# A change to a kernel

A Trainium2 kernel in raw Bass for eight cores. Each change is traced through the code before it is run; then its result is given, and at the end why.

## The inputs

From the reference program:

~~~python
D_MODEL = 2048
BATCH = 4
SEQ = 2048
DEPTH = 1
DEC_BATCH = 128
DEC_SEQ = 8
D_MIX = D_MODEL
D_A = (3 * D_MIX) // 8
D_B = (3 * D_MIX) // 8
D_X = D_MIX - D_A - D_B
H_A = 4
HD_A = D_A // H_A
CHUNK_A = 128
H_B = 4
DV_B = D_B // H_B
DK_B = DV_B // 2
D_BK = H_B * DK_B
GATE_RANK = 16
GATE_TAU = 16.0
CHUNK_B = 64
H_X = 4
HD_X = D_X // H_X
N_MEM = 256
EPS = 1e-6
IN_WIDTHS = (D_A, D_A, D_A, D_BK, D_BK, D_B, GATE_RANK, D_B, D_X, D_X)
D_IN = sum(IN_WIDTHS)
def setup_inputs(seed: int = 0) -> dict:
    key = jax.random.key(seed)
    ks = jax.random.split(key, 20)
    f32 = jnp.float32
    nrm = lambda k, s: jax.random.normal(k, s, f32)
    return {
        "x_prompt": nrm(ks[0], (BATCH, SEQ, D_MODEL)),
        "x_sample": nrm(ks[1], (DEC_BATCH, DEC_SEQ, D_MODEL)),
        "mem_prompt": nrm(ks[2], (BATCH, N_MEM, D_MODEL)),
        "state_gla": nrm(ks[3], (DEPTH, DEC_BATCH, H_B, DK_B, DV_B)),
        "cache_mem_k": nrm(ks[4], (DEPTH, DEC_BATCH, N_MEM, H_X, HD_X)),
        "cache_mem_v": nrm(ks[5], (DEPTH, DEC_BATCH, N_MEM, H_X, HD_X)),
        "norm_w": 1.0 + 0.02 * nrm(ks[6], (DEPTH, D_MODEL)),
        "w_in": nrm(ks[7], (DEPTH, D_MODEL, D_IN)) * D_MODEL ** -0.5,
        "a_vnorm_w": 1.0 + 0.02 * nrm(ks[8], (DEPTH, D_A)),
        "a_ws": nrm(ks[9], (DEPTH, H_A, CHUNK_A, CHUNK_A)) * CHUNK_A ** -0.5,
        "a_bs": 0.02 * nrm(ks[10], (DEPTH, H_A, CHUNK_A)),
        "b_wa": nrm(ks[11], (DEPTH, GATE_RANK, D_BK)) * GATE_RANK ** -0.5,
        "b_ba": 0.02 * nrm(ks[12], (DEPTH, D_BK)),
        "b_onorm_w": 1.0 + 0.02 * nrm(ks[13], (DEPTH, DV_B)),
        "mem_norm_w": 1.0 + 0.02 * nrm(ks[14], (DEPTH, D_MODEL)),
        "w_mem_kv": nrm(ks[15], (DEPTH, D_MODEL, 2 * D_X)) * D_MODEL ** -0.5,
        "w_out": nrm(ks[16], (DEPTH, D_MIX, D_MODEL)) * D_MIX ** -0.5,
        "final_norm_w": 1.0 + 0.02 * nrm(ks[17], (D_MODEL,)),
    }
~~~

## The kernel

This version passes the check below. Parts that the changes do not touch are left out, as marked.

~~~python
import numpy as np
from contextlib import ExitStack
import concourse.bass as bass
import concourse.mybir as mybir
from concourse.bass_utils import run_bass_kernel_spmd
F32 = mybir.dt.float32
BF16 = mybir.dt.bfloat16
AF = mybir.ActivationFunctionType
ALU = mybir.AluOpType
AX = mybir.AxisListType
D = 2048
DIN = 5648
# ... lines 13 to 23 left out
SLABS = {"k": ("in", C_BK, 384, 0, None), "q": ("in", C_BQ, 384, 1, ("M_mm", 15)), "v0": ("in", C_BV, 384, 2, ("M_mm", 15)),
# ... lines 25 to 54 left out
    def at(self, name, *key):
        return 1 if self.known is None else self.known.noted[(name,) + key]
# ... lines 57 to 64 left out
def program(book):
    nc = bass.Bass("TRN2", target_bir_lowering=False)
    up, at, last = book.up, book.at, book.last
    dr = {}
    def din(name, shape):
        dr[name] = nc.dram_tensor(name, list(shape), F32, kind="ExternalInput").ap()
    def dout(name, shape):
        dr[name] = nc.dram_tensor(name, list(shape), F32, kind="ExternalOutput").ap()
    din("xp", [1024, D]); din("xpre", [1024, D]); din("xs", [128, D]); din("mem", [256, D])
    din("s0", [16, 384, 192]); din("ckT", [16, 512, 256]); din("cv", [16, 256, 512])
    din("normw", [128, 16]); din("memw", [128, 16]); din("w_in", [D, DIN]); din("a_vnorm_w", [1, 768])
    din("wsT", [128, 4, 128]); din("wsTs", [128, 4, 128]); din("biasT", [128, 6, 128]); din("biasS", [128, 6, 128])
    din("bwa", [17, 384]); din("b_onorm_w", [1, 192])
    din("w_mem_kv", [D, 1024]); din("w_out", [D, D]); din("final_norm_w", [1, D])
    dout("yp", [1024, D]); dout("ys", [128, D]); dout("mkT", [512, 256]); dout("mv", [256, 512])
    dout("sp", [384, 192]); dout("ss", [16, 384, 192]); dout("cvs", [128, 768])
# ... lines 81 to 83 left out
    with ExitStack() as es:
        S = Sems(nc, es)
        base = (nc.sbuf_base + 31) // 32 * 32
        place = {"at": base}
        def sb(name, shape, dt):
            n = int(np.prod(shape[1:])) * (4 if dt == F32 else 2)
            t = nc.alloc_sbuf_tensor_at(name, list(shape), dt, offset=place["at"])
            place["at"] += (n + 31) // 32 * 32
            assert place["at"] <= nc.sbuf_usable_end, name
            return t
        def area(start):
            place["at"] = start
        P = [es.enter_context(nc.psum_tensor(f"P{i}", [128, 512], F32)) for i in range(6)]
# ... lines 97 to 121 left out
        amx = sb("amx", [128, 12, 4], F32); anb = sb("anb", [128, 12, 4], F32); asm = sb("asm", [128, 12, 4], F32); ars = sb("ars", [128, 12, 4], F32)
        gend = sb("gend", [128, 4], F32)
        dec = sb("dec", [128, 3, 24], F32)
        H0 = place["at"]
        ident_f = sb("ident_f", [128, 128], F32)
        area(H0)
        hT = sb("hT", [128, 16, NT], BF16)
        BR0 = place["at"]
        branchT = sb("branchT", [128, 16, NT], BF16)
        W0 = place["at"]
        W = [sb(f"W{i}", [128, 16, 384], BF16) for i in range(4)]
        K0 = place["at"]
        area(BR0)
        preT = sb("preT", [128, 16, 1024], BF16)
        ex_p = [sb(f"ex_p{i}", [128, 512], F32) for i in range(2)]
        area(BR0)
        M = sb("M", [128, 16, 384], BF16)
        hmT = sb("hmT", [128, 16, 256], BF16)
        kob_p = sb("kob_p", [128, 8, 384], BF16)
        area(W0 + 12288)
        x_tok = sb("x_tok", [128, 8, D], BF16)
        ws_f = sb("ws_f", [128, 4, 128], F32)
        wss_f = sb("wss_f", [128, 4, 128], F32)
        area(K0)
        xf = [sb(f"xf{i}", [128, D], F32) for i in range(3)]
        xsb = [sb(f"xsb{i}", [128, D], BF16) for i in range(2)]
        rT = sb("rT", [17, NT], F32)
        gte = [sb(f"gte{i}", [128, 512], F32) for i in range(2)]
        gtl = [sb(f"gtl{i}", [128, 512], F32) for i in range(2)]
# ... lines 151 to 156 stand in the diff
        area(K0)
        kin = sb("kin", [128, 6, NT], BF16)
        kout = sb("kout", [128, 3, NT], BF16)
        qin = sb("qin", [128, 3, NT], BF16)
        L1 = place["at"]
        area(G0)
        vb = sb("vb", [128, 9, 768], BF16)
        L2 = place["at"]
        qxT = sb("qxT", [128, 4, NT], BF16)
        L3 = place["at"]
        ob = sb("ob", [128, 768], BF16)
        Psf = sb("Psf", [128, 256], F32)
        Psn = sb("Psn", [128, 256], BF16)
        area(L1)
        mxsb = [sb("mxsb0", [128, D], BF16)]
        mxf0 = sb("mxf0", [128, D], F32)
        assert place["at"] <= G0
        area(L2)
        mxf1 = sb("mxf1", [128, D], F32)
        area(BR0 + 12288 + 8192 + 6144)
        mxsb.append(sb("mxsb1", [128, D], BF16))
        area(L1)
        S0f = [sb(f"S0f{i}", [128, 3, 192], F32) for i in range(3)]
        obs = sb("obs", [128, 768], BF16)
        area(BR0)
        S0b = [sb(f"S0b{i}", [128, 6, 192], BF16) for i in range(2)]
        Qp = [sb(f"Qp{i}", [128, 3, 128], BF16) for i in range(2)]
        Vp = [sb(f"Vp{i}", [128, 768], BF16) for i in range(2)]
        sTs = sb("sTs", [128, 4, 128], BF16)
# ... lines 186 to 214 left out
        xres = [sb(f"xres{i}", [128, D], F32) for i in range(2)]
# ... lines 216 to 218 left out
        ysl = [sb(f"ysl{i}", [128, D], F32) for i in range(2)]
        wf_b = sb("wf_b", [128, D], F32)
# ... lines 221 to 226 left out
        def pe_program(pe):
# ... lines 228 to 255 left out
            def rows_tr(i):
                pe.wait_ge(S["xsb"], at("xsb", i))
                for half in range(2):
                    free(f"T{half}")
                    for k in range(8):
                        src = x_tok[:, i, :] if i < 8 else xsb[i % 2][:] if i < 17 else mxsb[i - 17][:]
                        kk = half * 8 + k
                        ins = pe.transpose(out=T[half][:, k * 128:(k + 1) * 128], in_=src[:, kk * 128:(kk + 1) * 128], identity=ident[:])
                    ins.then_inc(S["xtr"], up("xtr", i, half))
                    held[f"T{half}"] = ("hT", i, half)
            def decay(g, b):
                t0, n = (PB if g == "p" else TB)[b]
                hi = 4 * b + 3 if g == "p" else (8 + 3 * b + 2)
                pe.wait_ge(S["hT"], at("hT", hi, 1))
                br = take(("r", g, b))
                for k in range(16):
                    ins = pe.matmul(P[br][0:16, 0:n], lhsT=rw[:, k, :], rhs=(preT if g == "p" else hT)[:, k, t0:t0 + n], start=(k == 0), stop=(k == 15))
                ins.then_inc(S["r_mm"], up("r_mm", g, b))
                held[br] = ("rT", g, b)
            def z(g, b):
                t0, n = (PB if g == "p" else TB)[b]
                pe.wait_ge(S["rT"], at("rT", g, b))
                for c in range(3):
                    bz = take(("z", g, b, c))
                    pe.matmul(P[bz][:, 0:n], lhsT=bwa[0:17, c * 128:(c + 1) * 128], rhs=rT[0:17, t0:t0 + n], start=True,
                              stop=True).then_inc(S["z_mm"], up("z_mm", g, b, c))
                    held[bz] = ("sp", g, b, c)
            def keys(g, b, c, w):
                t0, n = (PB if g == "p" else TB)[b]
                bk = take(("k", g, b, c))
                feat(bk, 128, preT if g == "p" else hT, t0, n, w, c * 128, "k_mm", g, b, c)
                held[bk] = ("kout", g, b, c)
            def gate(name, c, b):
                sl, c0 = GATES[name][c]
                t0, n = TB[b]
                w = slab(sl) if b == 0 else W[SLABS[sl][3]]
                bg = take((name, c, b))
                feat(bg, 128, hT, t0, n, w, c0, "g_mm", name, c, b)
                held[bg] = ("gu", c, b) if name == "au" else ("sg", name, c, b)
            def fill(items):
                for name, c, b in items:
                    gate(name, c, b)
            pe.wait_ge(S["cst"], at("cst", "ident"))
            for i in range(4):
                rows_tr(i)
            pe.wait_ge(S["w_r"], at("w_r"))
# ... lines 302 to 334 stand in the diff
                for t in range(8):
# ... lines 336 to 344 stand in the diff
                keys("m", b, c, wk)
            w = slab("q")
            for c, b in main_blocks():
                t0, n = TB[b]
                bq = take(("q", b, c))
                feat(bq, 128, hT, t0, n, w, c * 128, "q_mm", b, c)
                held[bq] = ("qin", b, c)
            wv = [slab("v0"), slab("v1")]
            pe.wait_ge(S["Ma"], at("Ma", 14))
            pe.wait_ge(S["Md"], at("Md", 15))
            sA, sB = take("SA"), take("SB")
            for h in range(4):
                for c, r0, rn in PIECES[h]:
                    dst = P[sB][r0:r0 + rn, 0:192] if c == 2 else P[sA][r0:r0 + rn, c * 192:(c + 1) * 192]
                    for k in range(16):
                        ins = pe.matmul(dst, lhsT=M[:, k, c * 128 + r0:c * 128 + r0 + rn], rhs=wv[h // 2][:, k, (h % 2) * 192:(h % 2 + 1) * 192],
                                        start=(k == 0), stop=(k == 15))
            ins.then_inc(S["S_mm"], up("S_mm"))
            held[sA] = held[sB] = ("Sst", -1)
            for half in range(2):
                for t in (8, 0, 1, 2, 3, 4, 5, 6, 7):
                    b = take(("v", half, t))
                    tok(b, hT, tile_of(t), wv[half], 0, 384, "v_mm", half, t)
                    held[b] = ("vb", half, t)
            for i in (17, 18):
                rows_tr(i)
            pe.wait_ge(S["hT"], at("hT", 18, 1))
            w = slab("kv0")
# ... lines 373 to 408 left out
            def out_tr(ci):
                free("T0")
                pe.wait_ge(S["ob"], at("ob", ci, 3))
                src = obs if ci == 8 else ob
                for k in range(6):
                    ins = pe.transpose(out=T[0][:, k * 128:(k + 1) * 128], in_=src[:, k * 128:(k + 1) * 128], identity=ident[:])
# ... lines 415 to 576 left out
                        f0 = half * 384 + c * 128
                        parts = [(f0, 128, f0 // 192)] if f0 // 192 == (f0 + 127) // 192 else [(f0, 64, f0 // 192), (f0 + 64, 64, (f0 + 64) // 192)]
                        for f, m, h in parts:
                            ins = pe.matmul(P[b][f - f0:f - f0 + m, c * 128:(c + 1) * 128], lhsT=vnb[t % 2][:, f:f + m], rhs=Wm[:, h, :],
                                            start=True, stop=True)
                    ins.then_inc(S["mx_mm"], up("mx_mm", t, half))
                    held[b] = ("mg", t, half)
            for t in range(9):
                for half in range(2):
                    b = take(("av", t, half))
                    tok(b, hT, tile_of(t), wa[half], 0, 384, "av_mm", t, half)
                    held[b] = ("vnf", half) if t == 8 else ("vn", t, half)
                if t >= 1:
                    mix(t - 1)
            def y(t, q):
                b = take(("y", t, q))
                for k in range(16):
                    ins = pe.matmul(P[b][:, 0:512], lhsT=branchT[:, k, t * 128:(t + 1) * 128], rhs=wo[q][:, k, :], start=(k == 0), stop=(k == 15))
                ins.then_inc(S["y_mm"], up("y_mm", t, q))
                held[b] = ("y", t, q)
            for t in range(9):
                pe.wait_ge(S["mg"], at("mg", t, 1))
                for q in range(4):
                    if t == 0:
                        pe.wait_ge(S[f"wo{q}"], at(f"wo{q}"))
                    y(t, q)
                    if t == 0 and q == 0:
                        mix(8)
        def act_program(act):
# ... lines 606 to 614 stand in the diff
                    act.wait_ge(S["exq"], at("exq", 2, 2))
                act.activation(out=out, in_=src[:], func=AF.Square, accum_out=nss[:, i:i + 1]).then_inc(S["ss"], up("ss", i))
            zs = [("p", b, c) for b in range(2) for c in range(3)] + [("m", b, c) for b in range(3) for c in range(3)]
            def r_copy(g, b):
                t0, n = (PB if g == "p" else TB)[b]
                act.wait_ge(S["r_mm"], at("r_mm", g, b))
                if g == "p" and b == 0:
                    act.wait_ge(S["cst"], at("cst", "rT"))
                if g == "m":
                    act.wait_ge(S["z_mm"], at("z_mm", "p", 1, 2))
                act.copy(out=rT[0:16, t0:t0 + n], in_=P[bank_of["r", g, b]][0:16, 0:n]).then_inc(S["rT"], up("rT", g, b))
            def softplus(g, b):
                n = (PB if g == "p" else TB)[b][1]
                for c in range(3):
                    i = zs.index((g, b, c))
                    act.wait_ge(S["zc"], at("zc", g, b, c))
                    act.activation(out=gte[i % 2][:, 0:n], in_=gte[i % 2][:, 0:n], func=AF.Exp, scale=-1.0).then_inc(S["gte"], up("gte", g, b, c))
                    act.wait_ge(S["gte"], at("gte", g, b, c))
                    if i >= 2:
                        act.wait_ge(S["G"], at("G", *zs[i - 2]))
                    act.activation(out=gtl[i % 2][:, 0:n], in_=gte[i % 2][:, 0:n], func=AF.Ln, bias=1.0).then_inc(S["gtl"], up("gtl", g, b, c))
            def prefix_decay(b, c):
                j = 3 * b + c
                act.wait_ge(S["gend"], at("gend"))
                if j >= 2:
                    act.wait_ge(S["kout"], at("kout", "p", *divmod(j - 2, 3)))
                act.activation(out=ex_p[j % 2][:], in_=G_p[:, c, b * 512:(b + 1) * 512], func=AF.Exp, scale=-1.0 / 16,
                               bias=gend[:, c:c + 1]).then_inc(S["ex_p"], up("ex_p", b, c))
            def kob_prefix(c):
                act.wait_ge(S["kp_tr"], at("kp_tr", c))
                act.copy(out=kob_p[:, :, c * 128:(c + 1) * 128], in_=T[c % 2][:].rearrange("p (t d) -> p t d", t=8)).then_inc(S["kob_p"], up("kob_p", c))
            def m_scale(k):
                act.wait_ge(S["M_mm"], at("M_mm", k))
                act.activation(out=M[:, k, :], in_=P[bank_of["M", k]][:, 0:384], func=AF.Copy, scale=normw[:, k:k + 1]).then_inc(S["Ma"], up("Ma", k))
            def silu(name, c, b):
                t0, n = TB[b]
                act.wait_ge(S["g_mm"], at("g_mm", name, c, b))
                act.activation(out=branchT[:, GATE_K[name] + c, t0:t0 + n], in_=P[bank_of[name, c, b]][:, 0:n], func=AF.Silu
                               ).then_inc(S["sg"], up("sg", name, c, b))
# ... lines 654 to 684 stand in the diff
            act.activation(out=dec[:, :, 0:8], in_=G[:, :, 127:1024:128], func=AF.Exp, scale=1.0 / 16).then_inc(S["dec"], up("dec", "p"))
            act.activation(out=dec[:, :, 8:24], in_=G[:, :, 1031:1152:8], func=AF.Exp, scale=1.0 / 16).then_inc(S["dec"], up("dec", "s"))
            for j, (c, b) in enumerate(main_blocks()):
                t0, n = TB[b]
                if j >= 2:
                    act.wait_ge(S["kout"], at("kout", "m", *main_blocks()[j - 2][::-1]))
                else:
                    act.wait_ge(S["kob_p"], at("kob_p", 2))
                act.activation(out=ex["exg"][j % 2][:], in_=G[:, c, t0:t0 + n], func=AF.Exp, scale=-1.0 / 16).then_inc(S["exk"], up("exk", b, c))
                act.wait_ge(S["ce"], at("ce", b, c))
                act.activation(out=ex["ce"][j % 2][:], in_=ex["ce"][j % 2][:], func=AF.Exp, scale=1.0 / 16).then_inc(S["exe"], up("exe", b, c))
            for j, (c, b) in enumerate(main_blocks()):
                t0, n = TB[b]
                i = (j + 1) % 2
                if j >= 2:
                    act.wait_ge(S["qin"], at("qin", *main_blocks()[j - 2][::-1]))
                else:
                    act.wait_ge(S["kout"], at("kout", "m", *main_blocks()[7 + j][::-1]))
                act.activation(out=ex["exg"][i][:], in_=G[:, c, t0:t0 + n], func=AF.Exp, scale=1.0 / 16).then_inc(S["exq"], up("exq", b, c))
            act.wait_ge(S["exq"], at("exq", 2, 2))
            for half in range(2):
                for j, t in enumerate((8, 0, 1, 2, 3, 4, 5, 6, 7)):
                    act.wait_ge(S["v_mm"], at("v_mm", half, t))
                    act.copy(out=vb[:, t, half * 384:(half + 1) * 384], in_=P[bank_of["v", half, t]][:, 0:384]).then_inc(S["vb"], up("vb", half, t))
                    if half == 1 and j in (4, 6):
                        square(17 + (j - 4) // 2)
            for j in range(8):
                what = ("k", j) if j < 4 else ("v", (j - 4) // 2, j % 2)
                act.wait_ge(S["kv_mm"], at("kv_mm", *what))
                if j >= 2:
                    act.wait_ge(S[f"kvo{j % 2}"], at(f"kvo{j % 2}", j - 2))
                else:
                    act.wait_ge(S["xsb"], at("xsb", 18))
                act.copy(out=kst[j % 2][:], in_=P[bank_of[("kvk", j) if j < 4 else ("kvv", (j - 4) // 2, j % 2)]][:, 0:256]).then_inc(S["kst"], up("kst", j))
            for c in range(4):
                for b in range(3):
                    t0, n = TB[b]
                    act.wait_ge(S["xq_mm"], at("xq_mm", c, b))
                    if c == 0 and b == 0:
                        act.wait_ge(S["xsb"], at("xsb", 18))
# ... lines 725 to 800 left out
        def dve_program(dve):
            def features(i):
                if i < 8:
                    dst, t0, w = preT, i * 128, normw
                elif i < 17:
                    dst, t0, w = hT, (i - 8) * 128, normw
                else:
                    dst, t0, w = hmT, (i - 17) * 128, memw
                for half in range(2):
                    dve.wait_ge(S["xtr"], at("xtr", i, half))
                    dve.tensor_tensor(out=dst[:, half * 8:(half + 1) * 8, t0:t0 + 128], in0=T[half][:].rearrange("p (k i) -> p k i", k=8),
                                      in1=w[:, half * 8:(half + 1) * 8].unsqueeze(2).broadcast_to([128, 8, 128]),
                                      op=ALU.mult).then_inc(S["hT"], up("hT", i, half))
# ... lines 814 to 827 left out
                                         op0=ALU.mult, op1=ALU.max).then_inc(S["sp"], up("sp", g, b, c))
                dve.wait_ge(S["sp"], at("sp", g, b, c))
                if g == "p":
                    if b:
                        dve.wait_ge(S["G"], at("G", g, 0, c))
                    dve.tensor_tensor_scan(out=G_p[:, c, t0:t0 + n], data0=ones_b[:, 0:n], data1=gtl[i % 2][:, 0:n],
                                           initial=G_p[:, c, t0 - 1:t0] if b else 0.0, op0=ALU.mult, op1=ALU.subtract).then_inc(S["G"], up("G", g, b, c))
                else:
                    dve.tensor_tensor_scan(out=G[:, c, t0:t0 + n], data0=resets[:, 1 if b == 2 else 0, :], data1=gtl[i % 2][:, 0:n],
                                           initial=0.0, op0=ALU.mult, op1=ALU.subtract).then_inc(S["G"], up("G", g, b, c))
            def gates(g, b):
                clamp(g, b, 0)
                clamp(g, b, 1)
                scan(g, b, 0)
                clamp(g, b, 2)
                scan(g, b, 1)
                scan(g, b, 2)
            def prefix_key(b, c):
                j = 3 * b + c
                dve.wait_ge(S["k_mm"], at("k_mm", "p", b, c))
                dve.wait_ge(S["ex_p"], at("ex_p", b, c))
                dve.tensor_tensor(out=kout_p[:, c, b * 512:(b + 1) * 512], in0=P[bank_of["k", "p", b, c]][:], in1=ex_p[j % 2][:],
                                  op=ALU.mult).then_inc(S["kout"], up("kout", "p", b, c))
            dve.memset(pm[:], 0.0).then_inc(S["pm"], up("pm", "zero"))
            dve.wait_ge(S["pm"], at("pm", "zero"))
            for p, (r0, rn) in enumerate(PIECE_ROWS):
                dve.memset(pm[r0:r0 + rn, p:p + 1], 1.0).then_inc(S["pm"], up("pm", p))
            dve.wait_ge(S["cdma"], last("cdma"))
# ... lines 856 to 889 stand in the diff
            for c, b in main_blocks():
                t0, n = TB[b]
                j = 3 * b + c
                pk = P[bank_of["k", "m", b, c]]
                dve.wait_ge(S["k_mm"], at("k_mm", "m", b, c))
                dve.wait_ge(S["exk"], at("exk", b, c))
                for p in (2 * c, 2 * c + 1):
                    dve.scalar_tensor_tensor(out=kin[:, p, t0:t0 + n], in0=pk[:, 0:n], scalar=pm[:, p:p + 1], in1=ex["exg"][j % 2][:],
                                             op0=ALU.mult, op1=ALU.mult).then_inc(S["kin"], up("kin", b, p))
                dve.wait_ge(S["exe"], at("exe", b, c))
                dve.tensor_tensor(out=kout[:, c, t0:t0 + n], in0=pk[:, 0:n], in1=ex["ce"][j % 2][:], op=ALU.mult).then_inc(S["kout"], up("kout", "m", b, c))
            for c, b in main_blocks():
                t0, n = TB[b]
                i = (3 * b + c + 1) % 2
                dve.wait_ge(S["q_mm"], at("q_mm", b, c))
                dve.wait_ge(S["exq"], at("exq", b, c))
                dve.scalar_tensor_tensor(out=qin[:, c, t0:t0 + n], in0=P[bank_of["q", b, c]][:, 0:n], scalar=96.0 ** -0.5, in1=ex["exg"][i][:],
                                         op0=ALU.mult, op1=ALU.mult).then_inc(S["qin"], up("qin", b, c))
            dve.wait_ge(S["S_mm"], at("S_mm"))
            dve.tensor_copy(out=Sst[:, 0:2, :].rearrange("p c e -> p (c e)"), in_=P[bank_of["SA"]][:, 0:384]).then_inc(S["Sst"], up("Sst", -1, 0))
            dve.tensor_copy(out=Sst[:, 2, :], in_=P[bank_of["SB"]][:, 0:192]).then_inc(S["Sst"], up("Sst", -1))
            features(17)
            features(18)
            for j in range(8):
                dve.wait_ge(S["kst"], at("kst", j))
                if j < 4:
                    dve.tensor_copy(out=KT[:, j, :], in_=P[bank_of["kvk", j]][:, 0:256]).then_inc(S["KT"], up("KT", j))
                else:
# ... lines 918 to 945 left out
            for s in range(16):
# ... lines 947 to 949 left out
                for c in range(3):
                    src = P[bank_of["uB", s]][:, 0:192] if c == 2 else P[bank_of["uA", s]][:, c * 192:(c + 1) * 192]
                    dve.scalar_tensor_tensor(out=S0f[s % 3][:, c, :], in0=S0f[s % 3][:, c, :], scalar=dec[:, c, 8 + s:9 + s], in1=src,
# ... lines 953 to 955 left out
            def state(ci):
                dve.wait_ge(S["st_mm"], at("st_mm", ci))
                dve.wait_ge(S["Sb"], at("Sb", ci))
                for c in range(3):
                    src = P[bank_of["cB", ci]][:, 0:192] if c == 2 else P[bank_of["cA", ci]][:, c * 192:(c + 1) * 192]
                    if ci:
                        dve.wait_ge(S["Sst"], at("Sst", ci - 1, c))
                    dve.scalar_tensor_tensor(out=Sst[:, c, :], in0=Sst[:, c, :], scalar=dec[:, c, ci:ci + 1], in1=src,
                                             op0=ALU.mult, op1=ALU.add).then_inc(S["Sst"], up("Sst", ci, c))
            def row_max(t, half, src, heads):
                dve.tensor_reduce(out=amx[:, t, 2 * half:2 * half + heads], in_=src, axis=AX.X, op=ALU.max).then_inc(S["amx"], up("amx", t, half))
# ... lines 967 to 979 left out
            def xs_gate(g):
                dve.wait_ge(S["xs_pv"], at("xs_pv", 4 * g + 3))
                dve.wait_ge(S["sg"], at("sg", "xg", 3, 2))
                for h in range(4):
                    dst = branchT[:, 12 + h, 1024 + 32 * g:1056 + 32 * g].rearrange("p (s i) -> p s i", s=4)
                    src = P[bank_of["xv", g]][:, 0:128].rearrange("p (s h i) -> p s h i", s=4, h=4)[:, :, h, :]
                    dve.tensor_tensor(out=dst, in0=src, in1=dst, op=ALU.mult).then_inc(S["xsg"], up("xsg", g, h))
# ... lines 987 to 1038 left out
            def mixed(t):
                bias = biasS if t == 8 else biasT
                for half in range(2):
                    dve.wait_ge(S["mx_mm"], at("mx_mm", t, half))
                    src = P[bank_of["mx", t, half]][:, 0:384].rearrange("p (c i) -> p c i", c=3)
                    dst = branchT[:, half * 3:half * 3 + 3, t * 128:(t + 1) * 128]
                    dve.tensor_tensor(out=src, in0=src, in1=bias[:, half * 3:half * 3 + 3, :], op=ALU.add).then_inc(S["mb"], up("mb", t, half))
                    dve.wait_ge(S["mb"], at("mb", t, half))
                    dve.tensor_tensor(out=dst, in0=src, in1=dst, op=ALU.mult).then_inc(S["mg"], up("mg", t, half))
            for t in range(9):
                dve.wait_ge(S["vrs"], at("vrs", t))
                for half in range(2):
                    src, w = P[bank_of["av", t, half]][:, 0:384], wv_b[:, half * 384:(half + 1) * 384]
                    if t == 8:
                        dve.scalar_tensor_tensor(out=vnf[:, half * 384:(half + 1) * 384], in0=src, scalar=vrs[:, t:t + 1], in1=w, op0=ALU.mult,
                                                 op1=ALU.mult).then_inc(S["vnf"], up("vnf", half))
                    else:
                        dve.scalar_tensor_tensor(out=vnb[t % 2][:, half * 384:(half + 1) * 384], in0=src, scalar=vrs[:, t:t + 1], in1=w, op0=ALU.mult,
# ... lines 1057 to 1060 left out
                dve.wait_ge(S["y_mm"], at("y_mm", t, q))
                dve.wait_ge(S[f"xr{t % 2}"], at(f"xr{t % 2}", t))
                if t >= 2:
                    dve.wait_ge(S[f"yo{t % 2}"], at(f"yo{t % 2}", t - 2))
                dve.tensor_tensor(out=ysl[t % 2][:, q * 512:(q + 1) * 512], in0=P[bank_of["y", t, q]][:], in1=xres[t % 2][:, q * 512:(q + 1) * 512],
                                  op=ALU.add).then_inc(S["y"], up("y", t, q))
            def y_scale(t):
                dve.wait_ge(S["yrs"], at("yrs", t))
                dve.wait_ge(S["wf"], at("wf"))
                dve.scalar_tensor_tensor(out=ysl[t % 2][:], in0=ysl[t % 2][:], scalar=yrs[:, t:t + 1], in1=wf_b[:], op0=ALU.mult,
                                         op1=ALU.mult).then_inc(S["yn"], up("yn", t))
            for t in range(9):
                for q in range(4):
                    y_add(t, q)
                    if t == 0 and q == 0:
                        mixed(8)
                    if t >= 1 and q == 0:
                        y_scale(t - 1)
            y_scale(8)
        def pool_program(pool):
            def load(name):
                src, c0, n, slot, before = SLABS[name]
                if before is not None:
                    pool.wait_ge(S[before[0]], at(*before))
                pool.dma_start(out=W[slot][:, :, 0:n], in_=wview[src][:, :, c0:c0 + n]).then_inc(S["w_" + name], up("w_" + name, by=16))
            def rows(i):
                pool.wait_ge(S["ss"], at("ss", i))
                pool.tensor_scalar(out=nms[:, i:i + 1], in0=nss[:, i:i + 1], scalar1=1.0 / D, scalar2=EPS, op0=ALU.mult, op1=ALU.add
                                   ).then_inc(S["nms"], up("nms", i))
# ... lines 1090 to 1095 stand in the diff
                    dst, src = xsb[i % 2][:], xf[i % 3]
                else:
                    dst, src = mxsb[i - 17][:], (mxf0, mxf1)[i - 17]
                pool.tensor_scalar(out=dst, in0=src[:], scalar1=nrs[:, i:i + 1], scalar2=1.0, op0=ALU.mult, op1=ALU.mult
                                   ).then_inc(S["xsb"], up("xsb", i))
            pool.memset(ones_f[:], 1.0).then_inc(S["cst"], up("cst", "ones_f"))
            pool.dma_start(out=rw[:], in_=wview["in"][:, :, C_BR:C_BR + 16]).then_inc(S["w_r"], up("w_r", by=16))
            load("k")
            pool.memset(ones_b[:], 1.0).then_inc(S["cst"], up("cst", "ones_b"))
            pool.memset(mhalf[:], -0.5).then_inc(S["cst"], up("cst", "mhalf"))
            pool.memset(rT[:], 1.0).then_inc(S["cst"], up("cst", "rT"))
            pool.memset(resets[:], 1.0).then_inc(S["cst"], up("cst", "resets"))
            pool.wait_ge(S["cst"], at("cst", "resets"))
            pool.memset(resets[:, 0, 0:384:128], 0.0).then_inc(S["cst"], up("cst", "resets0"))
            pool.memset(resets[:, 1, 0:256:128], 0.0).then_inc(S["cst"], up("cst", "resets1"))
            pool.memset(resets[:, 1, 256:384:8], 0.0).then_inc(S["cst"], up("cst", "resets2"))
            pool.wait_ge(S["cst"], at("cst", "ones_f"))
            pool.affine_select(out=ident_f[:], in_=ones_f[:, 0:128], pattern=[[-1, 128]], compare_op=ALU.is_equal, fill=0.0, base=0,
                               channel_multiplier=1).then_inc(S["cst"], up("cst", "ident_f"))
            pool.wait_ge(S["cst"], at("cst", "ident_f"))
            pool.tensor_copy(out=ident[:], in_=ident_f[:]).then_inc(S["cst"], up("cst", "ident"))
            pool.affine_select(out=maskT[:], in_=ones_f[:, 0:128], pattern=[[1, 128]], compare_op=ALU.is_ge, fill=0.0, base=0,
                               channel_multiplier=-1).then_inc(S["cst"], up("cst", "maskT"))
            pool.affine_select(out=blockmask[:], in_=ones_f[:, 0:16], pattern=[[-8, 16]], compare_op=ALU.is_ge, fill=0.0, base=0,
                               channel_multiplier=1).then_inc(S["cst"], up("cst", "bm0"))
            pool.wait_ge(S["cst"], at("cst", "maskT"))
            pool.affine_select(out=maskS[:], in_=maskT[:], pattern=[[-8, 16], [0, 8]], compare_op=ALU.is_ge, fill=0.0, base=0,
                               channel_multiplier=1).then_inc(S["cst"], up("cst", "ms0"))
            pool.wait_ge(S["cst"], at("cst", "ms0"))
# ... lines 1125 to 1166 left out
            def state_in(s):
                if s < 2:
                    if s == 0:
                        pool.wait_ge(S["xtr"], at("xtr", 18, 1))
# ... lines 1171 to 1265 left out
            load_out(0)
            load_out(1)
            for t in range(8):
                pool.wait_ge(S["ars"], at("ars", t))
                if t:
                    pool.wait_ge(S["pp_tr"], at("pp_tr", t - 1))
                pool.tensor_tensor(out=Pn[:].rearrange("p (h n) -> p h n", h=4), in0=Pf[t % 2][:].rearrange("p (h n) -> p h n", h=4),
                                   in1=ars[:, t, :].unsqueeze(2).broadcast_to([128, 4, 256]), op=ALU.mult).then_inc(S["Pn"], up("Pn", t))
                if t == 1:
                    load("av1")
            pool.wait_ge(S["xp_pv"], at("xp_pv", 1, 3))
            load_out(2)
            load_out(3)
            for t in range(9):
                pool.wait_ge(S["vss"], at("vss", t, 1))
                pool.tensor_tensor(out=vsum[:, t:t + 1], in0=vss[:, t, 0:1], in1=vss[:, t, 1:2], op=ALU.add).then_inc(S["vsum"], up("vsum", t))
                pool.wait_ge(S["vsum"], at("vsum", t))
                pool.tensor_scalar(out=vms[:, t:t + 1], in0=vsum[:, t:t + 1], scalar1=1.0 / 768, scalar2=EPS, op0=ALU.mult, op1=ALU.add
                                   ).then_inc(S["vms"], up("vms", t))
                pool.wait_ge(S["vms"], at("vms", t))
                pool.tensor_tensor(out=vrs[:, t:t + 1], in0=vms[:, t:t + 1], in1=mhalf[:, 0:1], op=ALU.pow).then_inc(S["vrs"], up("vrs", t))
            for t in range(9):
                pool.wait_ge(S["yss"], at("yss", t))
                pool.tensor_scalar(out=yms[:, t:t + 1], in0=yss[:, t:t + 1], scalar1=1.0 / D, scalar2=EPS, op0=ALU.mult, op1=ALU.add
                                   ).then_inc(S["yms"], up("yms", t))
                pool.wait_ge(S["yms"], at("yms", t))
                pool.tensor_tensor(out=yrs[:, t:t + 1], in0=yms[:, t:t + 1], in1=mhalf[:, 0:1], op=ALU.pow).then_inc(S["yrs"], up("yrs", t))
        def sp_program(sp):
            def load_rows(i):
# ... lines 1295 to 1300 stand in the diff
            sp.dma_start(out=normw[:], in_=dr["normw"]).then_inc(S["cdma"], up("cdma", "normw", by=16))
            load_rows(2)
            sp.dma_start(out=memw[:], in_=dr["memw"]).then_inc(S["cdma"], up("cdma", "memw", by=16))
            sp.dma_start(out=wo_b[:], in_=dr["b_onorm_w"].partition_broadcast(128)).then_inc(S["cdma"], up("cdma", "wo", by=16))
            sp.dma_start(out=bwa[:], in_=dr["bwa"]).then_inc(S["cdma"], up("cdma", "bwa", by=16))
            sp.dma_start(out=ws_f[:], in_=dr["wsT"]).then_inc(S["cdma"], up("cdma", "ws", by=16))
            sp.dma_start(out=wss_f[:], in_=dr["wsTs"]).then_inc(S["cdma"], up("cdma", "wss", by=16))
            for i in range(3, 17):
                load_rows(i)
            sp.wait_ge(S["G"], at("G", "m", 2, 2))
            sp.dma_start(out=mxf0[:], in_=dr["mem"][0:128, :]).then_inc(S["mx0"], up("mx0", by=16))
            sp.wait_ge(S["qin"], at("qin", 2, 2))
            sp.dma_start(out=mxf1[:], in_=dr["mem"][128:256, :]).then_inc(S["mx1"], up("mx1", by=16))
            for j in range(8):
                sp.wait_ge(S["kst"], at("kst", j))
                dst = dr["mkT"][j * 128:(j + 1) * 128, :] if j < 4 else dr["mv"][(j % 2) * 128:(j % 2 + 1) * 128, ((j - 4) // 2) * 256:((j - 4) // 2 + 1) * 256]
                sp.dma_start(out=dst, in_=kst[j % 2][:]).then_inc(S[f"kvo{j % 2}"], up(f"kvo{j % 2}", j, by=16))
            def load_state(s):
                if s >= 3:
                    sp.wait_ge(S[f"so{s % 3}"], at(f"so{s % 3}", s - 3))
                sp.dma_start(out=S0f[s % 3][:], in_=dr["s0"][s].rearrange("(c p) e -> p c e", c=3)).then_inc(S[f"s0{s % 3}"], up(f"s0{s % 3}", s, by=16))
            sp.wait_ge(S["xtr"], at("xtr", 18, 1))
            for s in range(3):
                load_state(s)
            for s in range(16):
                sp.wait_ge(S["Snew"], at("Snew", s, 2))
                sp.dma_start(out=dr["ss"][s].rearrange("(c p) e -> p c e", c=3), in_=S0f[s % 3][:]).then_inc(S[f"so{s % 3}"], up(f"so{s % 3}", s, by=16))
                if s >= 1 and s + 2 < 16:
                    load_state(s + 2)
# ... lines 1330 to 1332 left out
            for t in range(2):
                src = dr["xp"][t * 128:(t + 1) * 128, :]
                sp.dma_start(out=xres[t][:], in_=src).then_inc(S[f"xr{t}"], up(f"xr{t}", t, by=16))
# ... lines 1336 to 1343 left out
            for t in range(9):
                if t + 2 < 9:
                    sp.wait_ge(S["yss"], at("yss", t))
                    src = dr["xp"][(t + 2) * 128:(t + 3) * 128, :] if t + 2 < 8 else dr["xs"]
                    sp.dma_start(out=xres[t % 2][:], in_=src).then_inc(S[f"xr{t % 2}"], up(f"xr{t % 2}", t + 2, by=16))
# ... lines 1349 to 1364 left out
def kernel(x_prompt, x_sample, mem_prompt, state_gla, cache_mem_k, cache_mem_v,
# ... lines 1366 to 1370 left out
    w = f(w_in).reshape(D, DIN).copy()
# ... lines 1372 to 1380 left out
    shared = {
# ... lines 1382 to 1386 left out
        "w_mem_kv": f(w_mem_kv).reshape(D, 1024), "w_out": f(w_out).reshape(D, D), "final_norm_w": f(final_norm_w).reshape(1, D),
    }
    zeros_pre = np.zeros((1024, D), np.float32)
    in_maps = []
    for c in range(8):
# ... lines 1392 to 1395 left out
        m["xs"] = np.ascontiguousarray(x_sample[16 * c:16 * c + 16].reshape(128, D))
# ... lines 1397 to 1405 left out
    y_prompt = np.zeros((4, 2048, D), np.float32)
    y_sample = np.zeros((128, 8, D), np.float32)
# ... lines 1408 to 1412 left out
    for c in range(8):
# ... lines 1414 to 1416 left out
        y_sample[16 * c:16 * c + 16] = r["ys"].reshape(16, 8, D)
# ... lines 1418 to 1422 left out
        st_s[0, 16 * c:16 * c + 16].reshape(16, 384, 192)[:, KPERM] = r["ss"]
        cv_s[0, 16 * c:16 * c + 16] = r["cvs"].reshape(16, 8, 768)
    return (y_prompt, y_sample, mem_k, mem_v, st_p, st_s, cv_s)
~~~

## The check

Each version is built for the chip and then run in the instruction-level simulator with its race detector on. The run must end, and the outputs must be finite and agree with the reference within bounds. A version can fail by a data race, a semaphore race, a deadlock, NaN or inf, wrong values, a read of memory that it has not written, or a refusal by the build. The simulator fills memory that was never written with NaN and refuses most reads of bytes that still belong to an earlier tile. The race detector takes semaphore waits and drains, with what follows from them, as order. Queue order serves between TensorE's matmuls and transposes, except in the row-tile case below; on another engine it does not order a compute instruction's write after an earlier compute instruction's read, whatever the distance. It also counts as data races, when nothing orders them, two engines on one PSUM bank and 32-partition quadrant, reads included; two matmuls from different row tiles of one tiling mode into one bank and quadrant; and two Pool instructions in which different Q7 cores both read or both write the same 16 partitions, the cores being counted from each operand's start partition. A wait on an engine's compute instruction covers its earlier compute instructions. Most reads of SBUF or PSUM bytes last written under another tensor's name are refused, padding included.

## Change 1, to the kernel above

~~~diff
--- before.py
+++ after.py
@@ -151,6 +151,7 @@
         G0 = place["at"]
         G_p = sb("G_p", [128, 3, 1024], F32)
         kout_p = sb("kout_p", [128, 3, 1024], BF16)
+        junk = sb("junk", [128, D], BF16)
         area(G0)
         G = sb("G", [128, 3, NT], F32)
         ex = {n: [sb(f"{n}{i}", [128, 384], F32) for i in range(2)] for n in ("exg", "ce")}
@@ -302,33 +303,28 @@
             pe.wait_ge(S["cdma"], last("cdma"))
             banks(0, 1, 2)
             decay("p", 0)
-            rows_tr(4)
             z("p", 0)
             wk = slab("k")
             banks(3, 4, 5)
             for c in range(3):
                 keys("p", 0, c, wk)
-                rows_tr(5 + c)
+                rows_tr(4 + c)
+            rows_tr(7)
             banks(0, 1, 2)
             decay("p", 1)
+            z("p", 1)
             rows_tr(8)
-            z("p", 1)
-            rows_tr(9)
-            rows_tr(10)
             for c in range(3):
                 keys("p", 1, c, wk)
             banks(3, 4, 5, 0, 1, 2)
-            rows_tr(11)
             for c in range(3):
+                rows_tr(9 + c)
                 free(f"T{c % 2}")
                 pe.wait_ge(S["kout"], at("kout", "p", 1, c))
                 for t in range(8):
                     ins = pe.transpose(out=T[c % 2][:, t * 128:(t + 1) * 128], in_=kout_p[:, c, t * 128:(t + 1) * 128], identity=ident[:])
                 ins.then_inc(S["kp_tr"], up("kp_tr", c))
                 held[f"T{c % 2}"] = ("kob_p", c)
-                rows_tr(12 + c)
-            decay("m", 0)
-            z("m", 0)
             pe.wait_ge(S["kob_p"], at("kob_p", 2))
             for k in range(16):
                 b = take(("M", k))
@@ -336,9 +332,9 @@
                     ins = pe.matmul(P[b][:, 0:384], lhsT=x_tok[:, t, k * 128:(k + 1) * 128], rhs=kob_p[:, t, :], start=(t == 0), stop=(t == 7))
                 ins.then_inc(S["M_mm"], up("M_mm", k))
                 held[b] = ("Ma" if k % 2 == 0 else "Md", k)
-                if k in (5, 11):
-                    rows_tr(15 + k // 6)
-            for b in (1, 2):
+                if k % 3 == 2:
+                    rows_tr(12 + k // 3)
+            for b in range(3):
                 decay("m", b)
                 z("m", b)
             for c, b in main_blocks():
@@ -606,9 +602,9 @@
             def square(i):
                 if i < 17:
                     act.wait_ge(S[f"x{i % 3}"], at(f"x{i % 3}", i))
-                    if i >= 10:
-                        act.wait_ge(S["xtr"], at("xtr", i - 2, 1))
-                    out, src = (x_tok[:, i, :] if i < 8 else xsb[i % 2][:]), xf[i % 3]
+                    if i:
+                        act.wait_ge(S["ss"], at("ss", i - 1))
+                    out, src = junk[:], xf[i % 3]
                 else:
                     act.wait_ge(S[f"mx{i - 17}"], at(f"mx{i - 17}"))
                     out, src = mxsb[i - 17][:], (mxf0, mxf1)[i - 17]
@@ -654,31 +650,27 @@
             def silus(items):
                 for name, c, b in items:
                     silu(name, c, b)
-            for i in range(5):
+            for i in range(4):
                 square(i)
             r_copy("p", 0)
-            square(5)
             softplus("p", 0)
-            for i in range(6, 10):
+            for i in range(4, 8):
                 square(i)
             r_copy("p", 1)
             softplus("p", 1)
-            square(10)
-            square(11)
             for b in range(2):
                 for c in range(3):
                     prefix_decay(b, c)
+            for i in range(8, 11):
+                square(i)
             for c in range(3):
+                square(11 + c)
                 kob_prefix(c)
-                square(12 + c)
-            r_copy("m", 0)
-            softplus("m", 0)
-            square(15)
             for k in range(0, 16, 2):
                 m_scale(k)
-                if k == 6:
-                    square(16)
-            for b in (1, 2):
+                if k in (2, 6, 10):
+                    square(14 + (k - 2) // 4)
+            for b in range(3):
                 r_copy("m", b)
                 softplus("m", b)
             act.wait_ge(S["G"], at("G", "m", 2, 2))
@@ -856,34 +848,28 @@
             dve.wait_ge(S["cst"], at("cst", "maskT"))
             dve.tensor_tensor(out=WT[:], in0=ws_f[:], in1=maskT[:].unsqueeze(1).broadcast_to([128, 4, 128]), op=ALU.mult).then_inc(S["WT"], up("WT", 0))
             dve.tensor_tensor(out=WTs[:], in0=wss_f[:], in1=maskT[:].unsqueeze(1).broadcast_to([128, 4, 128]), op=ALU.mult).then_inc(S["WT"], up("WT", 1))
-            for i in range(5):
+            for i in range(4):
                 features(i)
             gates("p", 0)
-            for i in range(5, 9):
+            for i in range(4, 8):
                 features(i)
             gates("p", 1)
             dve.wait_ge(S["G"], at("G", "p", 1, 2))
             dve.tensor_scalar(out=gend[:, 0:3], in0=G_p[:, :, 1023], scalar1=1.0 / 16, scalar2=None, op0=ALU.mult).then_inc(S["gend"], up("gend"))
-            features(9)
-            features(10)
             for b in range(2):
                 for c in range(3):
                     prefix_key(b, c)
-                    if b == 1 and c == 0:
-                        features(11)
-            for c in range(3):
-                features(12 + c)
-            gates("m", 0)
+            for i in range(8, 12):
+                features(i)
             def m_scale(k):
                 dve.wait_ge(S["M_mm"], at("M_mm", k))
                 dve.tensor_scalar(out=M[:, k, :], in0=P[bank_of["M", k]][:, 0:384], scalar1=normw[:, k:k + 1], scalar2=None,
                                   op0=ALU.mult).then_inc(S["Md"], up("Md", k))
             for k in range(1, 16, 2):
                 m_scale(k)
-                if k == 5:
-                    features(15)
-                if k == 11:
-                    features(16)
+                if k in (1, 5, 7, 11, 13):
+                    features({1: 12, 5: 13, 7: 14, 11: 15, 13: 16}[k])
+            gates("m", 0)
             gates("m", 1)
             gates("m", 2)
             dve.wait_ge(S["pm"], last("pm"))
@@ -1090,6 +1076,8 @@
                 pool.wait_ge(S["nms"], at("nms", i))
                 pool.tensor_tensor(out=nrs[:, i:i + 1], in0=nms[:, i:i + 1], in1=mhalf[:, 0:1], op=ALU.pow).then_inc(S["nrs"], up("nrs", i))
                 pool.wait_ge(S["nrs"], at("nrs", i))
+                if 10 <= i < 17:
+                    pool.wait_ge(S["xtr"], at("xtr", i - 2, 1))
                 if i < 8:
                     dst, src = x_tok[:, i, :], xf[i % 3]
                 elif i < 17:
@@ -1295,6 +1283,8 @@
                 src, t = TILES[i]
                 if i >= 3:
                     sp.wait_ge(S["xsb"], at("xsb", i - 3))
+                if i == 4:
+                    sp.wait_ge(S["w_k"], at("w_k"))
                 sp.dma_start(out=xf[i % 3][:], in_=src[t * 128:(t + 1) * 128, :]).then_inc(S[f"x{i % 3}"], up(f"x{i % 3}", i, by=16))
             load_rows(0)
             load_rows(1)
~~~

### Trace

1. Hunks in order.
   - Layout: `junk`, [128, 2048] BF16, 4096 bytes, placed after `kout_p`.
   - PE: the row transposes `rows_tr(4..16)` are respaced. `rows_tr(8)` stays before the prefix block-1 keys, 9 to 11 go beside the `kp_tr` transposes, 12 to 16 go into the M loop, and `decay("m", 0)` and `z("m", 0)` move after it.
   - ACT `square`: output becomes `junk`, a wait on `ss` of i-1 is added, and the `xtr` wait goes.
   - ACT main order: squares 4 to 7 follow `softplus("p", 0)`, 8 to 10 follow the six `prefix_decay` calls, 11 to 13 go beside `kob_prefix`, and 14 to 16 go into the M loop.
   - DVE order: features 4 to 7, 8 to 11 after all `prefix_key`, 12 to 16 inside `m_scale`, then `gates("m", 0)`.
   - Pool `rows`: the `xtr` wait for 10 <= i < 17 arrives here.
   - SP `load_rows`: a wait on `w_k` at i = 4.

2. Where does `junk` lie? `G_p` takes 3·1024·4 = 12288 bytes and `kout_p` 6144, so `junk` spans G0+18432 to G0+22528. After `area(G0)`, `G` takes 3·1152·4 = 13824, then `exg0`, `exg1`, `ce0`, `ce1` of 1536 each, so `ce1` spans 18432 to 19968 and shares bytes with `junk`. `mxf1` at L2 = G0+13824 shares them too, up to 22016. Could a square race with a `ce1` write? The last `junk` write is `square(16)`. Its `ss` releases Pool `rows(16)`, then `xsb`, PE `rows_tr(16)`, `xtr`, and DVE `features(16)`, ahead of DVE's later work. The exact `ce` write is left out; its exponential on ACT comes after `G` ("m",2,2), so by the printed positions that use is apart from the squares, and the write likely is too. `junk` itself is never read.

3. Two successive squares write the same `junk`. For i = 1 the line `act.wait_ge(S["ss"], at("ss", i - 1))` orders the second write after the first; i = 0 has no predecessor. That closes the write-after-write on ACT.

4. The `xsb` buffers: formerly ACT wrote them in `square`, so it needed the `xtr` wait. Now only Pool writes `xsb[i % 2]`, and `if 10 <= i < 17: pool.wait_ge(S["xtr"], at("xtr", i - 2, 1))` stands before that write. For i = 8 and 9 the buffers are fresh. `xf[i % 3]` is refilled after `xsb` of i-3, and that Pool instruction itself waited on `ss`, so both readers are done.

5. SP's wait at i = 4: `w_k` is raised by Pool's `load("k")`, whose `SLABS` entry has `None` as its predecessor. The DMA depends on no later row, so this wait is met.

6. First stretch, by hand. PE transposes 0 to 3, and ACT squares 0 to 3 feed them. `decay("p", 0)` needs `hT` (3,1), and DVE has done features 0 to 3. ACT `r_copy("p", 0)` follows, then PE `z("p", 0)`. `softplus("p", 0)` alternates with DVE `gates("p", 0)`. PE issues `keys("p", 0, 0)`, then `rows_tr(4)` waits for `square(4)`, which follows `softplus("p", 0)` and needs nothing PE has yet to issue. Rows 4 to 7 pass likewise, with DVE features 4 to 7 freeing `T0` and `T1`. `decay("p", 1)` needs `hT` (7,1), which arrives; ACT then runs `r_copy("p", 1)` and `softplus("p", 1)` against `z("p", 1)` and `gates("p", 1)`. No block here.

7. Middle stretch. PE's next items are `rows_tr(8)` and only then `for c in range(3): keys("p", 1, c, wk)`. `rows_tr(8)` begins with `pe.wait_ge(S["xsb"], at("xsb", i))`, the ninth `xsb` increment. Only Pool `rows` raises it in the printed code, and `rows(8)` starts with `pool.wait_ge(S["ss"], at("ss", i))`. So PE waits for ACT's `square(8)`.

8. Where is `square(8)` on ACT? It stands in `for i in range(8, 11): square(i)`, after the loop over all six `prefix_decay(b, c)`. Can ACT finish that loop without the block-1 keys? With j = 3b + c:
   - j = 0, 1: only `gend`, given by DVE after `gates("p", 1)`.
   - j = 2, 3, 4: `kout` at `divmod(0..2, 3)`, that is (0,0), (0,1), (0,2). Their `prefix_key` needs `k_mm` ("p",0,c), already issued, and `ex_p` of the same j. These pass.
   - j = 5: `kout` at `divmod(3, 3)` = (1,0), the fourth `kout` increment.

9. That fourth increment comes from DVE `prefix_key(1, 0)`, which begins `dve.wait_ge(S["k_mm"], at("k_mm", "p", 1, 0))`. The matching matmuls are in `keys("p", 1, 0, wk)`, behind `rows_tr(8)` on PE. The chain closes: PE `rows_tr(8)` waits on `xsb` 8; Pool waits on `ss` 8; ACT has `square(8)` behind `prefix_decay(1, 2)`, which waits on `kout` (1,0); DVE waits on `k_mm` ("p",1,0); PE has that behind `rows_tr(8)`.

10. Could some other increment meet one of these? `kout` ("p",1,0) is preceded on DVE only by the three block-0 keys; the "m" increments come much later in DVE's program. `ss` is raised for 8 only by `square(8)`, and later squares stand behind it. The omitted Pool lines hold the order of the `rows` calls, but any order still needs nine `xsb` increments, while only squares 0 to 7 can complete. PE cannot reach past a semaphore wait in its own stream: the Trainium skill's TensorE page allows only weight loads to be pulled ahead, and matmuls stay in program order.

11. Did the old order avoid this? There `square(6)` to `square(11)` ran before the `prefix_decay` loop and PE needed only rows up to 10 before the block-1 keys, so the cycle did not exist. The new order moves the square without moving `rows_tr(8)` behind the keys.

12. Remaining places, briefly. The M loop pairs `rows_tr(12)` at k = 2 with `square(14)` at k = 2 and `features(12)` after k = 1. `gates("m", 2)` writes `G` over `kout_p` only after `M_mm` 15, past the `kp_tr` reads. These come after the blocked point.

13. Ranking: no race or unwritten read appears before the blocked point. The cycle in steps 7 to 9 rests on fixed per-engine order and is met on every schedule. The forecast is that the run stops with PE, Pool, ACT and DVE waiting on each other around row tile 8.

Verdict before the run: it deadlocks (chance of passing: 2 in 100).

### Result

The version deadlocked.

~~~text
DeadlockException: Deadlock detected!
simulate(): machine quiescent with 5 timeline(s) still parked — deadlock:
  Core 0: DVE waits for PE, PE waits for PL, PL waits for ACT, ACT waits for DVE.
  Core 0: DVE is stuck at I-5992 (EventSemaphore, just before kernel.py:841): k_mm (Sem110) is 3 and must be >= 4. PE I-458 (Matmult, kernel.py:251) would add 1, but comes 35 instructions after I-423, where PE is stuck; 11 more instructions would add to it.
  Core 0: PE is stuck at I-423 (EventSemaphore, just before kernel.py:264): xsb (Sem101) is 8 and must be >= 9. PL I-7068 (TensorScalarPtr, kernel.py:1087) would add 1, but comes 5 instructions after I-7063, where PL is stuck; 10 more instructions would add to it.
  Core 0: PL is stuck at I-7063 (EventSemaphore, just before kernel.py:1074): ss (Sem198) is 8 and must be >= 9. ACT I-5290 (Activation, kernel.py:612) would add 1, but comes 4 instructions after I-5286, where ACT is stuck; 10 more instructions would add to it.
  Core 0: ACT is stuck at I-5286 (EventSemaphore, just before kernel.py:637): kout (Sem112) is 3 and must be >= 4. DVE I-5994 (TensorTensor, kernel.py:841) would add 1, but comes 2 instructions after I-5992, where DVE is stuck; 11 more instructions would add to it.
  Core 0: SP is stuck at I-7587 (EventSemaphore, just before kernel.py:1288): xsb (Sem101) is 8 and must be >= 9. PL I-7068 (TensorScalarPtr, kernel.py:1087) would add 1, but comes 5 instructions after I-7063, where PL is stuck; 10 more instructions would add to it.
~~~

## Trying a fix

Steps 7 to 9 found this cycle. The message confirms it: `k_mm` 3 of 4, `xsb` 8 of 9, `ss` 8 of 9, `kout` 3 of 4. The repair must put `rows_tr(8)` behind the block-1 keys, where `square(8)` and `features(8)` already stand.

~~~diff
--- before.py
+++ after.py
@@ -314,7 +314,7 @@
             decay("p", 1)
             z("p", 1)
-            rows_tr(8)
             for c in range(3):
                 keys("p", 1, c, wk)
+            rows_tr(8)
             banks(3, 4, 5, 0, 1, 2)
             for c in range(3):
~~~

The block-1 keys need only `preT`, `w_k` and banks freed by block-1 gates, so `kout` reaches 4 and `square(8)` follows. `rows_tr(8)` still precedes `rows_tr(9)`, and `features(8)` frees `T` for it. Recounting rows 9 to 16 against `kob_prefix`, `m_scale` and Pool's `xtr` wait finds no further cycle. The remaining risk is a race over `junk` or an order in left-out Pool lines that the first fault hid; it looks small. Chance of passing: 88 in 100.

The patched version passed the check.

The run confirms that no engine stays parked and that the `junk` writes and Pool's left-out order raise no fault in the simulator; the patched version was not run on a chip. The patch cures the fault. Row 8's transposes no longer precede the block-1 keys. The "must put" written before the patch is too strong: only `keys("p", 1, 0, wk)` had to precede `rows_tr(8)`, or `square(8)` could stand before the `prefix_decay` loop.

## Why change 1 failed

The deciding rule is that an engine's own stream does not pass an unmet semaphore wait. It comes from the order of the waits in the code, and the run bears it out. Before the change, ACT ran `square(8)` ahead of the `prefix_decay` loop, so PE's early row waits could be met without a block-1 key. On a chip the same waits would likely hang (not run); the Trainium skill's debugging page lists unsatisfiable waits among the causes of hangs.

The trace in hindsight. The forecast was right, and by the real cause: steps 7 to 9 decided it and hold. Step 10's remark that any order of the `rows` calls still needs nine `xsb` increments is borne out by Pool being stuck on `ss`. Step 2 on the `ce` write and step 10 on Pool's order of `rows` rested partly on left-out lines. The pass of the patched version settles the doubts of steps 2 and 12 for the simulator only. The trace named no second fault, and none showed.

To carry over. When row work is respaced on several engines at once, take each moved producer and list the waits now ahead of it on its own engine. Then check that none of them needs work queued behind the consumer's wait on another engine.
